# Pruning of semaphore waits across the ACT, DVE and PE programs, with tidied helper conditionals

A Trainium2 kernel in raw Bass, reviewed for correctness before it was run.

## The reference

~~~python
import math
import jax, jax.numpy as jnp
from jax import lax
import numpy as np
D_MODEL = 2048
BATCH = 1
SEQ = 256
DEPTH = 1
N_Q_HEADS = 16
N_KV_HEADS = 4
HEAD_DIM = 64
WINDOW = 128
ATTN_BLOCK = 128
N_BUCKETS = 32
MAX_DISTANCE = 128
GLA_HEADS = 4
GLA_DK = D_MODEL // 2 // GLA_HEADS
GLA_DV = D_MODEL // GLA_HEADS
GLA_LOWRANK = 16
GLA_NORMALIZER = 16.0
GLA_CHUNK = 64
D_FF = 5632
CONV_WIDTH = 3
EPS = 1e-6
NEG_INF = -1e30
ATTN_Q_W = N_Q_HEADS * HEAD_DIM
ATTN_KV_W = N_KV_HEADS * HEAD_DIM
GLA_K_W = GLA_HEADS * GLA_DK
GLA_V_W = GLA_HEADS * GLA_DV
IN_SPLITS = (ATTN_Q_W, ATTN_KV_W, ATTN_KV_W, GLA_K_W, GLA_K_W, GLA_V_W, GLA_V_W, GLA_LOWRANK, D_MODEL, D_MODEL)
D_IN = sum(IN_SPLITS)
kernel_name = "hybrid_swa_sink_gla_convffn_adaln"
def rms_norm(x, gain):
    xf = x.astype(jnp.float32)
    y = xf * lax.rsqrt(jnp.mean(xf * xf, axis=-1, keepdims=True) + EPS)
    return (y * gain.astype(jnp.float32)).astype(x.dtype)
def modulate(h, shift, scale):
    return h * (1 + scale[:, None, :]) + shift[:, None, :]
def t5_bucket(dist):
    max_exact = N_BUCKETS // 2
    d = jnp.maximum(dist, 0)
    large = max_exact + (jnp.log(jnp.maximum(d, 1).astype(jnp.float32) / max_exact)
                         / math.log(MAX_DISTANCE / max_exact) * (N_BUCKETS - max_exact)).astype(jnp.int32)
    large = jnp.minimum(large, N_BUCKETS - 1)
    return jnp.where(d < max_exact, d, large)
def sliding_window_attention(q, k, v, q_gain, k_gain, sinks, rel_bias_table):
    B, S = q.shape[0], q.shape[1]
    nb = S // ATTN_BLOCK
    G = N_Q_HEADS // N_KV_HEADS
    f32 = jnp.float32
    q = rms_norm(q, q_gain)
    k = rms_norm(k, k_gain)
    qb = q.reshape(B, nb, ATTN_BLOCK, N_KV_HEADS, G, HEAD_DIM)
    def band(t):
        tb = t.reshape(B, nb, ATTN_BLOCK, N_KV_HEADS, HEAD_DIM)
        prev = jnp.pad(tb, ((0, 0), (1, 0), (0, 0), (0, 0), (0, 0)))[:, :-1]
        return jnp.concatenate([prev, tb], axis=2)
    kb, vb = band(k), band(v)
    scores = jnp.einsum('bnqhgd,bnkhd->bhgnqk', qb, kb, preferred_element_type=f32) * (HEAD_DIM ** -0.5)
    i = jnp.arange(ATTN_BLOCK)[:, None]
    j = jnp.arange(2 * ATTN_BLOCK)[None, :]
    dist = i + ATTN_BLOCK - j
    in_window = (dist >= 0) & (dist < WINDOW)
    first_block = (jnp.arange(nb) == 0)[:, None, None]
    valid = in_window[None] & ~(first_block & (j < ATTN_BLOCK)[None])
    bias = rel_bias_table[t5_bucket(dist)].astype(f32)
    bias = bias.transpose(2, 0, 1).reshape(N_KV_HEADS, G, 1, ATTN_BLOCK, 2 * ATTN_BLOCK)
    scores = jnp.where(valid, scores + bias, NEG_INF)
    sink = sinks.astype(f32).reshape(N_KV_HEADS, G, 1, 1, 1)
    m = jnp.maximum(jnp.max(scores, axis=-1, keepdims=True), sink)
    p = jnp.exp(scores - m)
    probs = p / (jnp.sum(p, axis=-1, keepdims=True) + jnp.exp(sink - m))
    out = jnp.einsum('bhgnqk,bnkhd->bnqhgd', probs.astype(vb.dtype), vb)
    return out.reshape(B, S, ATTN_Q_W).astype(q.dtype)
def gated_linear_attention(q, k, v, gk_log, out_gate, o_gain):
    B, S = q.shape[0], q.shape[1]
    nc = S // GLA_CHUNK
    C = GLA_CHUNK
    f32 = jnp.float32
    def chunk(t):
        return t.astype(f32).reshape(B, nc, C, GLA_HEADS, t.shape[-1]).transpose(0, 3, 1, 2, 4)
    qc = chunk(q) * (GLA_DK ** -0.5)
    kc = chunk(k)
    vc = chunk(v)
    g = jnp.cumsum(chunk(gk_log), axis=3)
    g_last = g[:, :, :, -1:, :]
    q_dec = qc * jnp.exp(g)
    k_inv = kc * jnp.exp(-g)
    k_to_end = kc * jnp.exp(g_last - g)
    causal = jnp.tril(jnp.ones((C, C), dtype=bool))
    A = jnp.where(causal, jnp.einsum('bhnid,bhnjd->bhnij', q_dec, k_inv), 0.0)
    o_intra = jnp.einsum('bhnij,bhnjv->bhniv', A, vc)
    def step(state, inp):
        qd, kte, vv, decay = inp
        o = jnp.einsum('bhcd,bhdv->bhcv', qd, state)
        state = decay[..., None] * state + jnp.einsum('bhcd,bhcv->bhdv', kte, vv)
        return state, o
    xs = (jnp.moveaxis(q_dec, 2, 0), jnp.moveaxis(k_to_end, 2, 0), jnp.moveaxis(vc, 2, 0),
          jnp.moveaxis(jnp.exp(g_last[:, :, :, 0, :]), 2, 0))
    state0 = jnp.zeros((B, GLA_HEADS, GLA_DK, GLA_DV), f32)
    _, o_inter = lax.scan(step, state0, xs)
    o = o_intra + jnp.moveaxis(o_inter, 0, 2)
    o = o.transpose(0, 2, 3, 1, 4).reshape(B, S, GLA_HEADS, GLA_DV)
    o = rms_norm(o, o_gain) * jax.nn.silu(out_gate.astype(f32))
    return o.reshape(B, S, GLA_V_W).astype(q.dtype)
def conv_ffn(h, w_up, conv_w, conv_b, w_down):
    S = h.shape[1]
    u = h @ w_up
    up = jnp.pad(u, ((0, 0), (CONV_WIDTH - 1, 0), (0, 0)))
    y = conv_b
    for tap in range(CONV_WIDTH):
        y = y + conv_w[tap] * up[:, tap:tap + S]
    a, b = jnp.split(y, 2, axis=-1)
    return (jax.nn.silu(a) * b) @ w_down
def setup_inputs(seed: int = 0) -> dict:
    key = jax.random.key(seed)
    ks = jax.random.split(key, 24)
    f32 = jnp.float32
    L, D = DEPTH, D_MODEL
    def nrm(k, shape, scale):
        return jax.random.normal(k, shape, f32) * scale
    return {
        "x": nrm(ks[0], (BATCH, SEQ, D), 1.0),
        "c": nrm(ks[1], (BATCH, D), 1.0),
        "rel_bias_table": nrm(ks[2], (N_BUCKETS, N_Q_HEADS), 0.5),
        "w_ada": nrm(ks[3], (L, D, 6 * D), D ** -0.5),
        "b_ada": nrm(ks[4], (L, 6 * D), 0.02),
        "norm1_gain": 1.0 + nrm(ks[5], (L, D), 0.02),
        "w_in": nrm(ks[6], (L, D, D_IN), D ** -0.5),
        "q_norm_gain": 1.0 + nrm(ks[7], (L, HEAD_DIM), 0.02),
        "k_norm_gain": 1.0 + nrm(ks[8], (L, HEAD_DIM), 0.02),
        "attn_sinks": nrm(ks[9], (L, N_Q_HEADS), 0.5),
        "w_gk_up": nrm(ks[10], (L, GLA_LOWRANK, GLA_K_W), GLA_LOWRANK ** -0.5),
        "b_gk": nrm(ks[11], (L, GLA_K_W), 0.02),
        "gla_norm_gain": 1.0 + nrm(ks[12], (L, GLA_DV), 0.02),
        "w_branch_attn": nrm(ks[13], (L, ATTN_Q_W, D), ATTN_Q_W ** -0.5),
        "w_branch_gla": nrm(ks[14], (L, GLA_V_W, D), GLA_V_W ** -0.5),
        "w_out": nrm(ks[15], (L, D, D), D ** -0.5),
        "norm2_gain": 1.0 + nrm(ks[16], (L, D), 0.02),
        "w_ffn_up": nrm(ks[17], (L, D, 2 * D_FF), D ** -0.5),
        "ffn_conv_w": nrm(ks[18], (L, CONV_WIDTH, 2 * D_FF), CONV_WIDTH ** -0.5),
        "ffn_conv_b": nrm(ks[19], (L, 2 * D_FF), 0.02),
        "w_ffn_down": nrm(ks[20], (L, D_FF, D), D_FF ** -0.5),
    }
def reference(x, c, rel_bias_table, w_ada, b_ada, norm1_gain, w_in, q_norm_gain, k_norm_gain,
              attn_sinks, w_gk_up, b_gk, gla_norm_gain, w_branch_attn, w_branch_gla, w_out,
              norm2_gain, w_ffn_up, ffn_conv_w, ffn_conv_b, w_ffn_down):
    B, S = x.shape[0], x.shape[1]
    offsets = []
    acc = 0
    for width in IN_SPLITS[:-1]:
        acc += width
        offsets.append(acc)
    c_act = jax.nn.silu(c)
    for l in range(DEPTH):
        mod = c_act @ w_ada[l] + b_ada[l]
        shift1, scale1, gate1, shift2, scale2, gate2 = jnp.split(mod, 6, axis=-1)
        h = modulate(rms_norm(x, norm1_gain[l]), shift1, scale1)
        proj = h @ w_in[l]
        aq, ak, av, gq, gk, gv, gr, glr, ga, gb = jnp.split(proj, offsets, axis=-1)
        y_attn = sliding_window_attention(
            aq.reshape(B, S, N_Q_HEADS, HEAD_DIM),
            ak.reshape(B, S, N_KV_HEADS, HEAD_DIM),
            av.reshape(B, S, N_KV_HEADS, HEAD_DIM),
            q_norm_gain[l], k_norm_gain[l], attn_sinks[l], rel_bias_table)
        gk_log = jax.nn.log_sigmoid((glr @ w_gk_up[l] + b_gk[l]).astype(jnp.float32)) / GLA_NORMALIZER
        y_gla = gated_linear_attention(
            gq.reshape(B, S, GLA_HEADS, GLA_DK),
            gk.reshape(B, S, GLA_HEADS, GLA_DK),
            gv.reshape(B, S, GLA_HEADS, GLA_DV),
            gk_log.reshape(B, S, GLA_HEADS, GLA_DK),
            gr.reshape(B, S, GLA_HEADS, GLA_DV),
            gla_norm_gain[l])
        merged = (jax.nn.sigmoid(ga) * (y_attn @ w_branch_attn[l])
                  + jax.nn.sigmoid(gb) * (y_gla @ w_branch_gla[l]))
        x = x + gate1[:, None, :] * (merged @ w_out[l])
        h2 = modulate(rms_norm(x, norm2_gain[l]), shift2, scale2)
        x = x + gate2[:, None, :] * conv_ffn(h2, w_ffn_up[l], ffn_conv_w[l], ffn_conv_b[l], w_ffn_down[l])
    return x
_drawn_inputs = setup_inputs
def setup_inputs(seed=0):
    import zlib
    import numpy as np
    out = dict(_drawn_inputs(seed))
    spreads = {}
    factors = {'norm1_gain': 5.208,
     'q_norm_gain': 8.0,
     'k_norm_gain': 8.0,
     'attn_sinks': 200.0,
     'b_gk': 8.0,
     'gla_norm_gain': 8.0,
     'norm2_gain': 14.109,
     'ffn_conv_b': 16.573,
     'rel_bias_table': 5.2}
    for name, (base, spread) in spreads.items():
        noise = np.random.default_rng([zlib.crc32(name.encode()), seed]).standard_normal(out[name].shape)
        drawn = base * np.exp(spread * noise) if base else spread * noise
        out[name] = __import__('jax').numpy.asarray(drawn.astype(out[name].dtype))
    for name, factor in factors.items():
        out[name] = (out[name] * factor).astype(out[name].dtype)
    return out
~~~

## The kernel before

This version passed the check below.

Parts that the change does not touch are left out, as marked.

~~~python
from contextlib import ExitStack
import numpy as np
import concourse.bass as bass
from concourse import mybir
F32 = mybir.dt.float32
F32R = mybir.dt.float32r
ALU = mybir.AluOpType
ACT = mybir.ActivationFunctionType
AX = mybir.AxisListType
ds = bass.ds
P = 128
D = 2048
T = 256
KT = D // P
NB = 512
NT = NB // P
HQ, HKV, DH = 16, 4, 64
NBUCKETS, MAXDIST = 32, 128
GH, DK, DV, LR, CH = 4, 256, 512, 16, 64
FF = 5632
FT = FF // P
D_IN = 11792
EPS = 1e-6
NEG = -1e30
MASKED = NEG
C_AQ, C_AKV, C_GQ, C_GV, C_GR, C_GLR = 0, 1024, 1536, 3584, 5632, 7680
C_GA, C_GB = 7696, 9744
SLOTS = 4
AHEAD = 4
ADA_SLOTS = 4
ADA_W = 1024
ADA_COLS = ADA_W // P
U_AKV = 0
U_AQ = 8
U_GQK = 24
U_GV = 56
U_GR = 88
U_MERGE = 120
MERGE_UNITS = 8 + 8 + 4 + 8
U_WOUT = U_MERGE + 4 * MERGE_UNITS
U_UP = U_WOUT + 32
UP_STEPS = FF // NB
U_DOWN = U_UP + 16 * UP_STEPS
DOWN_UNITS = FT // 2
UNITS = U_DOWN + 4 * DOWN_UNITS
# ... lines 46 to 51 left out
class Run:
    def __init__(self, base, i=None, per=0):
        self.base, self.i, self.per = base, i, per
    def at(self, k=0):
        return self.base + k if self.i is None else self.i * self.per + (self.base + k)
    def slot(self, k):
# ... lines 58 to 63 left out
class Own:
    def __init__(self, eng, sem):
        self.eng, self.sem, self.n, self.i, self.per = eng, sem, 0, None, 0
    def __call__(self, instruction):
        instruction.then_inc(self.sem, 1)
        self.n += 1
        self.eng.wait_ge(self.sem, self.n if self.i is None else self.i * self.per + self.n)
    def enter(self, i, per):
        self.i, self.per, self.start = i, per, self.n
# ... lines 73 to 75 left out
def layer(nc, x, c, rel, w_ada, b_ada, g1, w_in, qg, kg, sinks, wgk, bgk, ggla, wba, wbg, wo, g2,
          w_up, conv_w, conv_b, w_dn, onehot, out):
    xs = nc.dram_tensor("x_featuremajor", (P, KT, T), F32, kind="Internal").ap()
# ... lines 79 to 86 left out
    KB = 1024
    base = 16512
    def sb(name, at, shape, dt=F32):
        return nc.alloc_sbuf_tensor_at(name, shape, dt, offset=base + int(at * KB))
    h_hi = sb("h_hi", 0, [P, KT, T], F32R)
# ... lines 92 to 173 left out
    ps = nc.alloc_psum_tensor("ps", [P, 2, NT, T], F32)
    b4 = nc.alloc_psum_tensor("b4", [P, NB], F32)
    b56 = nc.alloc_psum_tensor("b56", [P, NT, T], F32)
    b7 = nc.alloc_psum_tensor("b7", [P, NB], F32)
# ... lines 178 to 180 left out
    V_BADA = vec[:, 0, 0:96]
    V_G1 = vec[:, 0, 96:112]
    V_C = vec[:, 0, 112:128]
    V_G2 = vec[:, 1, 88:104]
    V_BGK = vec[:, 1, 104:112]
    V_GG = vec[:, 1, 112:116]
    V_QG = vec[:, 1, 116:117]
    V_KG = vec[:, 1, 117:118]
    with ExitStack() as ctx:
        def sem(name):
            return ctx.enter_context(nc.semaphore(name))
# ... lines 192 to 235 left out
        def _(sp):
            def load(u, k, src):
                if u.base + k >= SLOTS:
                    sp.wait_ge(lo_done, u.at(k - SLOTS + 1))
                sp.dma_start(stage[:, u.slot(k)], src).then_inc(stage_full[u.slot(k)], 16)
            def load_ada(a, k, kt, col):
                if a.base + k >= ADA_SLOTS:
                    sp.wait_ge(ada_done, a.at(k - ADA_SLOTS + 1))
                src = ada_k[:, kt, col] if isinstance(kt, int) else ada_k[:, ds(kt, 1), col].rearrange("p k n -> p (k n)")
                sp.dma_start(ada[:, a.slot(k)], src).then_inc(ada_full[a.slot(k)], 16)
            def store(b):
                sp.wait_ge(outs_ready, b + 1)
                sp.dma_start(out_t[:, :, b * NB:(b + 1) * NB], outs[:, b % 2]).then_inc(stored, 16)
            def rows(dram, n):
# ... lines 250 to 277 left out
            for b in range(2):
                for k in range(8):
                    load(Run(U_AQ + 8 * b), k, w_in_u[k][:, :, C_AQ + b * NB:C_AQ + (b + 1) * NB])
                if b == 0:
                    sp.wait_ge(k_ready, 1)
                    sp.dma_start(kS[0:DH], kT[DH:P]).then_inc(k_swapped, 16)
                    sp.dma_start(kS[DH:P], kT[0:DH]).then_inc(k_swapped, 16)
            def two_by_two(unit0, views, col0, chunk):
                with sp.Fori(0, 2) as i:
                    for b in range(2):
# ... lines 288 to 326 left out
        def _(pool):
# ... lines 328 to 338 left out
            pool.affine_select(out=bias[:, :, P:2 * P], in_=bias[:, :, P:2 * P], compare_op=ALU.is_ge, fill=MASKED,
                               base=0, pattern=[[0, HQ], [-1, P]], channel_multiplier=1).then_inc(bias_ready, 1)
            pool.wait_ge(bias_ready, 1)
            pool.affine_select(out=bias[:, :, 0:P], in_=bias[:, :, 0:P], compare_op=ALU.is_gt, fill=MASKED,
                               base=0, pattern=[[0, HQ], [1, P]], channel_multiplier=-1).then_inc(bias_ready, 1)
            pool.wait_ge(bias_ready, 2)
            pool.wait_ge(z_sb, 8)
# ... lines 346 to 351 left out
            pool.wait_ge(ps_free[1], 5)
            pool.memset(at[:], 0.0).then_inc(at_zero, 1)
            pool.wait_ge(at_zero, 1)
            for h in range(GH):
# ... lines 356 to 368 left out
        def _(act):
            own = Own(act, act_own)
            def hi(u, k):
                act.wait_ge(stage_full[u.slot(k)], u.landed(k))
                if u.base + k >= SLOTS:
                    act.wait_ge(used, u.at(k - SLOTS + 1))
                act.activation(w_hi[:, u.slot(k)], stage[:, u.slot(k)], ACT.Copy).then_inc(hi_done, 1)
            def rstd_of(dst, src, n):
                own(act.activation(dst, src, ACT.Ln, scale=1.0 / n, bias=eps[:, 0:1]))
                return act.activation(dst, dst, ACT.Exp, scale=-0.5)
            def results_out(b):
                act.wait_ge(y_tr, b + 1)
                if b >= 2:
                    act.wait_ge(stored, 16 * (b - 1))
                act.activation(outs[:, b % 2], b56[:].rearrange("p (a j) t -> p a (j t)", a=2), ACT.Copy).then_inc(outs_ready, 1)
            act.wait_ge(vec_ready, 1)
            act.activation(cact[:], V_C, ACT.Silu).then_inc(cact_ready, 1)
# ... lines 386 to 456 left out
            with act.Fori(0, 2) as i:
                own.enter(i, 2 * 5)
                for k in range(2):
                    n = i * 2 + k
                    u = Run(U_GR + 8 * k, i, 16)
                    hi(u, 4)
                    act.activation(eg[:], lg[:, ds(i * 4 + 2 * k, 2)], ACT.Exp, scale=1 / 16).then_inc(gla_exp, 1)
                    act.activation(en[:], lg[:, ds(i * 4 + 2 * k, 2)], ACT.Exp, scale=-1 / 16).then_inc(gla_exp, 1)
                    hi(u, 5)
                    act.wait_ge(gla_arg, n + 1)
# ... lines 467 to 471 left out
                    act.wait_ge(at_ps, n + 1)
                    own(act.activation(at[0:CH, 0:T], b7[0:CH, 0:T], ACT.Copy))
                    own(act.activation(at[CH:P, CH:T], b7[CH:P, CH:T], ACT.Copy))
                    own(act.activation(at[0:CH, T:T + P], b7[0:CH, T:T + P], ACT.Copy))
                    act.activation(at[CH:P, T + CH:T + P], b7[CH:P, T + CH:T + P], ACT.Copy).then_inc(at_sb, 1)
                    hi(u, 9)
                    act.wait_ge(o_ps, n + 1)
                    act.activation(osq[:], b56[:], ACT.Square).then_inc(osq_done, 1)
                    hi(u, 10)
                    act.wait_ge(oss_ps, n + 1)
                    rstd_of(rsg[:], hi_b4, DV).then_inc(rsg_ready, 1)
                    hi(u, 11)
                    act.wait_ge(used, u.at(8))
                    par = (1 + k) % 2
                    own(act.activation(sil[:], ps[:, par], ACT.Abs))
                    act.activation(sil[:], sil[:], ACT.Exp, scale=-1.0).then_inc(sil_ln, 1)
                    act.wait_ge(sil_ln, i * 4 + (2 * k + 1))
                    act.activation(sil[:], sil[:], ACT.Ln, bias=1.0).then_inc(sil_ln, 1)
                    act.wait_ge(sil_arg, n + 1)
                    act.activation(sil[:], sil[:], ACT.Exp).then_inc(sil_sig, 1)
                    act.wait_ge(yt_ready, n + 1)
                    act.activation(yg_hi[:, ds(i * 8 + 4 * k, 4)], yt[:], ACT.Copy).then_inc(yghi_done, 1)
                own.leave(2)
            with act.Fori(0, 4) as i:
                first = 0
                for b, (units, sig) in enumerate(((8, sig_a), (8, sig_b), (4, None), (8, None))):
                    u = Run(U_MERGE + first, i, MERGE_UNITS)
                    for k in range(AHEAD, units + AHEAD):
                        hi(u, k)
                    if sig is not None:
                        act.wait_ge(used, u.at(units))
                        act.wait_ge(mrg_ready, i)
                        act.activation(sig[:], ps[:, (1 + b) % 2], ACT.Sigmoid).then_inc(ps_free[(1 + b) % 2], 1)
                    first += units
                act.wait_ge(mrg_ready, i + 1)
                act.activation(m_hi[:, ds(i * 4, 4)], mrg[:], ACT.Copy).then_inc(mhi_done, 1)
            with act.Fori(0, 2) as i:
                for b in range(2):
                    u = Run(U_WOUT + 8 * b, i, 16)
                    for k in range(AHEAD, 8 + AHEAD):
                        hi(u, k)
                    act.wait_ge(ps_free[(1 + b) % 2], i + (16 + b))
                    act.wait_ge(x1sum, i * 2 + b)
                    act.activation(xsq2[:], x1[:, ds(i * 8 + 4 * b, 4)], ACT.Square).then_inc(x1sq_done, 1)
            act.wait_ge(n2_sum, 1)
            rstd_of(rs2[:], b7[:, 0:T], D).then_inc(n2_rstd, 1)
            for g in range(4):
                act.wait_ge(h2f, g + 1)
                act.activation(h2_hi[:, 4 * g:4 * g + 4], xr[:], ACT.Copy).then_inc(h2hi_done, 1)
            with act.Fori(0, UP_STEPS) as i:
                for b, cv in enumerate((cva, cvb)):
                    u = Run(U_UP + 8 * b, i, 16)
                    for k in range(AHEAD, 8 + AHEAD):
                        hi(u, k)
                    act.wait_ge(used, u.at(8))
                    act.wait_ge(gf_done, i)
                    for j in range(NT):
                        col = i * NT + (b * FT + j)
                        act.activation(cv[:, j], ps[:, (1 + b) % 2, j], ACT.Identity,
                                       scale=vec[:, 4, ds(col, 1)], bias=vec[:, 1, ds(col, 1)]).then_inc(cv0, 1)
                    if b == 0:
                        act.wait_ge(ps_free[1], i + 18)
                        act.activation(cva[:], cva[:], ACT.Silu).then_inc(sil_done, 1)
                act.wait_ge(gf_done, i + 1)
                act.activation(g_hi[:, ds(i * NT, NT)], cvb[:], ACT.Copy).then_inc(ghi_done, 1)
            for b in range(4):
                u = Run(U_DOWN + b * DOWN_UNITS)
                for k in range(AHEAD, DOWN_UNITS + AHEAD):
                    if u.base + k < UNITS:
                        hi(u, k)
                    if b and k == 8:
                        results_out(b - 1)
            results_out(3)
        @block.vector
        def _(dve):
            own = Own(dve, dve_own)
            TT, TS, STT = dve.tensor_tensor, dve.tensor_scalar, dve.scalar_tensor_tensor
            def lo(u, k):
                dve.wait_ge(hi_done, u.at(k + 1))
                TT(w_lo[:, u.slot(k)], stage[:, u.slot(k)], w_hi[:, u.slot(k)].bitcast(F32), ALU.subtract).then_inc(lo_done, 1)
            def times_c(a, k, kt):
                dve.wait_ge(ada_full[a.slot(k)], a.landed(k))
                dve.wait_ge(ada_done, a.at(k)) if not (a.i is None and a.base + k == 0) else None
                cc = cact[:, kt:kt + 1] if isinstance(kt, int) else cact[:, ds(kt, 1)]
                STT(out=acc[:], in0=ada[:, a.slot(k)], scalar=cc, in1=acc[:], op0=ALU.mult, op1=ALU.add).then_inc(ada_done, 1)
            def clear_acc():
                own(dve.memset(acc[:], 0.0))
            def take_mod(chunk):
                if isinstance(chunk, int):
                    dve.wait_ge(mod_red, chunk + 1)
                    TT(mod[:, 8 * chunk:8 * chunk + 8], modp, V_BADA[:, 8 * chunk:8 * chunk + 8], ALU.add).then_inc(mod_ready, 1)
                else:
                    dve.wait_ge(mod_red, chunk + 1)
                    TT(mod[:, ds(chunk * 8, 8)], modp, vec[:, 0, ds(chunk * 8, 8)], ALU.add).then_inc(mod_ready, 1)
                clear_acc()
            def h_lo_of(g):
                dve.wait_ge(hhi_done, g + 1)
                TT(h_lo[:, 4 * g:4 * g + 4], xT[:, 4 * g:4 * g + 4], h_hi[:, 4 * g:4 * g + 4].bitcast(F32), ALU.subtract).then_inc(h_ready, 1)
            dve.wait_ge(vec_tr, 5)
            own(dve.tensor_copy(vec[:, 0], b56[:, 0, 0:P]))
            dve.tensor_copy(vec[:, 1, 0:118], b56[:, 0, P:P + 118]).then_inc(vec_ready, 1)
            own(dve.tensor_copy(vec[:, 2, 0:88], b56[:, 1, 0:88]))
            own(dve.tensor_copy(vec[:, 3, 0:88], b56[:, 1, P:P + 88]))
            dve.tensor_copy(vec[:, 4, 0:88], b56[:, 2, 0:88]).then_inc(vec_ready, 1)
            clear_acc()
            dve.wait_ge(x_tr, 16)
            dve.tensor_copy(xT[:, 8:10], b4[:].rearrange("p (a t) -> p a t", a=2)).then_inc(xT_dve, 1)
            dve.tensor_copy(xT[:, 10:14], b56[:]).then_inc(xT_dve, 1)
            dve.tensor_copy(xT[:, 14:16], b7[:].rearrange("p (a t) -> p a t", a=2)).then_inc(xT_dve, 1)
# ... lines 581 to 583 left out
            for n in range(64):
                if n and n % KT == 0:
                    take_mod(n // KT - 1)
                times_c(a, n, n % KT)
# ... lines 588 to 601 left out
            take_mod(3)
            dve.wait_ge(mod_ready, 4)
            own(STT(out=a1[:], in0=mod[:, KT:2 * KT], scalar=1.0, in1=V_G1, op0=ALU.add, op1=ALU.mult))
            for g in range(4):
                for j in range(4):
                    kt = 4 * g + j
                    f = TS(xT[:, kt], xT[:, kt], a1[:, kt:kt + 1], mod[:, kt:kt + 1], ALU.mult, ALU.add)
                    if j < 3:
                        own(f)
                    else:
                        f.then_inc(hf_done, 1)
                if g:
# ... lines 614 to 628 left out
            with dve.Fori(0, 2) as i:
                for b in range(2):
                    u = Run(U_GQK + 8 * b, i, 16)
                    a = Run(KT * 4 + 4 * b, i, 8)
                    for k in range(AHEAD, 8 + AHEAD):
                        lo(u, k)
                        if k < 8:
                            times_c(a, k - 4, i * 8 + (4 * b + k - 4))
                    dve.wait_ge(used, u.at(8))
                    TS(gqk[:, ds(i * 8 + 4 * b, 4)], ps[:, (1 + b) % 2], 1.0, None, ALU.mult).then_inc(ps_free[(1 + b) % 2], 1)
            dve.wait_ge(glrT_ps, 2)
            dve.tensor_copy(glrT[:], b4[0:LR, T:2 * T]).then_inc(glrT_sb, 1)
            take_mod(4)
            for g in range(4):
# ... lines 643 to 669 left out
                own(dve.tensor_tensor_scan(lg[:, 2 * g], keep[:], lg[:, 2 * g], 0.0, ALU.mult, ALU.add))
                dve.tensor_tensor_scan(lg[:, 2 * g + 1], keep[:], lg[:, 2 * g + 1], 0.0, ALU.mult, ALU.add).then_inc(lg_ready, 1)
                lo(u, 7)
                times_c(a, 3, 4 * g + 3)
# ... lines 674 to 679 left out
                for k in range(9, 12):
                    lo(u, k)
                dve.wait_ge(used, u.at(8))
                dve.tensor_copy(gv[:, g], ps_tok[:, par]).then_inc(ps_free[par], 1)
                dve.wait_ge(yahi_done, g + 1)
# ... lines 685 to 690 left out
            with dve.Fori(0, 2) as i:
                own.enter(i, 2 * 10)
                for k in range(2):
# ... lines 694 to 700 left out
                    last = cum[:, :, :, CH - 1:CH]
                    qv = gqk[:, ds(i * 4 + 2 * k, 2)]
                    kv = gqk[:, ds(i * 4 + (2 * k + 8), 2)]
                    own(TT(kx[:].rearrange("p t (c j) -> p t c j", j=CH), last[:, :, 0:3].broadcast_to([P, 2, 3, CH]),
                           cum[:, :, 0:3], ALU.subtract))
                    q3 = qx[:].rearrange("p t (c j) -> p t c j", j=CH)
                    own(TT(q3[:, :, 0:3:2], cum[:, :, 2:4], last[:, :, 1:3].broadcast_to([P, 2, 2, CH]), ALU.add))
                    TT(q3[:, :, 1:2], q3[:, :, 2:3], last[:, :, 1:2].broadcast_to([P, 2, 1, CH]), ALU.add).then_inc(gla_arg, 1)
                    lo(u, 5)
                    times_c(a, 1, i * 8 + (4 * k + 1))
# ... lines 711 to 720 left out
                    for q in range(8, 12):
                        lo(u, q)
                    dve.wait_ge(rsg_ready, n + 1)
                    for j in range(NT):
                        own(STT(out=yt[:, j], in0=b56[:, j], scalar=V_GG[:, j:j + 1], in1=rsg[:], op0=ALU.mult, op1=ALU.mult))
# ... lines 726 to 729 left out
                    dve.wait_ge(ps_free[par], i + (6 + k))
                    TT(yt[:], yt[:], sil[:], ALU.mult).then_inc(yt_ready, 1)
                    dve.wait_ge(yghi_done, n + 1)
                    TT(yg_lo[:, ds(i * 8 + 4 * k, 4)], yt[:], yg_hi[:, ds(i * 8 + 4 * k, 4)].bitcast(F32), ALU.subtract).then_inc(yg_ready, 1)
                own.leave(2)
            take_mod(6)
            with dve.Fori(0, 4) as i:
                own.enter(i, 1)
                a = Run(KT * 7, i, KT)
                kt = 0
                first = 0
                for b, (units, extra) in enumerate(((8, (1, 1, 1, 2)), (8, (1, 1, 1, 2)), (4, ()), (8, (1, 2, 1, 2)))):
                    u = Run(U_MERGE + first, i, MERGE_UNITS)
                    par = (1 + b) % 2
                    for k in range(AHEAD, units + AHEAD):
                        lo(u, k)
                        for _ in range(extra[k - 4] if k < 8 and extra else 0):
                            times_c(a, kt, kt)
                            kt += 1
                    if b >= 2:
                        dve.wait_ge(used, u.at(units))
                        dve.wait_ge(ps_free[par], i * 2 + (6 + b))
                        if b == 2:
                            dve.wait_ge(mhi_done, i)
                            TT(mrg[:], ps[:, par], sig_a[:], ALU.mult).then_inc(ps_free[par], 1)
                        else:
                            TT(mrg2[:], ps[:, par], sig_b[:], ALU.mult).then_inc(ps_free[par], 1)
                            dve.wait_ge(ps_free[1], i * 2 + 9)
                            dve.wait_ge(ps_free[0], i * 2 + 10)
                            TT(mrg[:], mrg[:], mrg2[:], ALU.add).then_inc(mrg_ready, 1)
                            dve.wait_ge(mhi_done, i + 1)
                            TT(m_lo[:, ds(i * 4, 4)], mrg[:], m_hi[:, ds(i * 4, 4)].bitcast(F32), ALU.subtract).then_inc(m_done, 1)
                    first += units
                dve.wait_ge(mod_red, i + 8)
                TT(mod[:, ds(i * 8 + 56, 8)], modp, vec[:, 0, ds(i * 8 + 56, 8)], ALU.add).then_inc(mod_ready, 1)
                clear_acc()
                own.n -= 0
                own.leave(4)
            own(dve.memset(sqsum[:], 0.0))
            dve.wait_ge(x_back, 16)
            dve.wait_ge(mod_ready, 11)
            with dve.Fori(0, 2) as i:
                own.enter(i, 2 * 4)
                for b in range(2):
                    par = (1 + b) % 2
                    u = Run(U_WOUT + 8 * b, i, 16)
                    a = Run(KT * 11 + 4 * b, i, 8)
                    for k in range(AHEAD, 8 + AHEAD):
                        lo(u, k)
                        if k < 8:
                            times_c(a, k - 4, i * 8 + (4 * b + k - 4))
                    dve.wait_ge(used, u.at(8))
                    for j in range(NT):
                        xt = x1[:, ds(i * 8 + (4 * b + j), 1)]
                        f = STT(out=xt, in0=ps[:, par, j:j + 1], scalar=mod[:, ds(i * 8 + (32 + 4 * b + j), 1)], in1=xt, op0=ALU.mult, op1=ALU.add)
                        if j < NT - 1:
                            own(f)
                        else:
                            f.then_inc(ps_free[par], 1)
                    dve.wait_ge(x1sq_done, i * 2 + (b + 1))
                    own(dve.tensor_reduce(sqpart[:], xsq2[:].rearrange("p a t -> p t a"), AX.X, ALU.add))
                    TT(sqsum[:], sqsum[:], sqpart[:], ALU.add).then_inc(x1sum, 1)
                own.leave(2)
            take_mod(11)
            dve.wait_ge(mod_ready, 12)
            own(STT(out=a2[:], in0=mod[:, 4 * KT:5 * KT], scalar=1.0, in1=V_G2, op0=ALU.add, op1=ALU.mult))
            dve.wait_ge(n2_rstd, 1)
            for g in range(4):
# ... lines 798 to 800 left out
                for j in range(4):
                    kt = 4 * g + j
                    f = TS(xr[:, j], xr[:, j], a2[:, kt:kt + 1], mod[:, 3 * KT + kt:3 * KT + kt + 1], ALU.mult, ALU.add)
                    if j < 3:
                        own(f)
                    else:
                        f.then_inc(h2f, 1)
                dve.wait_ge(h2hi_done, g + 1)
                TT(h2_lo[:, 4 * g:4 * g + 4], xr[:], h2_hi[:, 4 * g:4 * g + 4].bitcast(F32), ALU.subtract).then_inc(h2_ready, 1)
            with dve.Fori(0, UP_STEPS) as i:
                own.enter(i, 2 * (NT * 2 - 1))
                for b, cv in enumerate((cva, cvb)):
# ... lines 813 to 816 left out
                    for j in range(NT):
                        col = i * NT + (b * FT + j)
                        dve.wait_ge(cv0, i * 8 + (4 * b + 2 * (j // 2) + 2))
                        own(STT(out=cv[:, j, 1:T], in0=ps[:, par, j, 0:T - 1], scalar=vec[:, 3, ds(col, 1)], in1=cv[:, j, 1:T], op0=ALU.mult, op1=ALU.add))
                        f = STT(out=cv[:, j, 2:T], in0=ps[:, par, j, 0:T - 2], scalar=vec[:, 2, ds(col, 1)], in1=cv[:, j, 2:T], op0=ALU.mult, op1=ALU.add)
                        if j < 3:
                            own(f)
                        else:
                            f.then_inc(ps_free[par], 1)
                dve.wait_ge(ps_free[0], i + 19)
                dve.wait_ge(sil_done, i + 1)
                TT(cvb[:], cva[:], cvb[:], ALU.mult).then_inc(gf_done, 1)
                dve.wait_ge(ghi_done, i + 1)
                TT(g_lo[:, ds(i * NT, NT)], cvb[:], g_hi[:, ds(i * NT, NT)].bitcast(F32), ALU.subtract).then_inc(g_ready, 1)
                own.leave(UP_STEPS)
            for b in range(4):
                par = (1 + b) % 2
                u = Run(U_DOWN + b * DOWN_UNITS)
                for k in range(AHEAD, DOWN_UNITS + AHEAD):
                    if u.base + k < UNITS:
                        lo(u, k)
                dve.wait_ge(used, u.at(DOWN_UNITS))
                dve.wait_ge(y_tr, b - 1) if b >= 2 else None
                dve.wait_ge(g_ready, UP_STEPS) if b == 0 else None
                for j in range(NT):
                    kt = 4 * b + j
                    f = STT(out=ytmp[:, par, j], in0=ps[:, par, j], scalar=mod[:, 5 * KT + kt:5 * KT + kt + 1], in1=x1[:, kt], op0=ALU.mult, op1=ALU.add)
                f.then_inc(ps_free[par], 1)
        @block.tensor
        def _(pe):
            def mm(out, lhsT, rhs, start, stop=False):
                return pe.matmul(out, lhsT, rhs, start=start, stop=stop, skip_group_check=True)
            def unit(u, k, par, xh, xl, last, kind="feature"):
                pe.wait_ge(lo_done, u.at(k + 1))
                s = u.slot(k)
                for q in range(2):
                    kt = 2 * k + q
                    end = last and q == 1
                    if kind in ("feature", "keys+values"):
                        for j in range(NT if kind == "feature" else 2):
                            cols = slice(j * P, (j + 1) * P)
                            o = ps[:, par, j]
                            mm(o, w_hi[:, s, q, cols], xh[:, kt], kt == 0 and j % 2 == 0)
                            mm(o, w_hi[:, s, q, cols], xl[:, kt], False)
                            f = mm(o, w_lo[:, s, q, cols], xh[:, kt], False, end)
                    if kind == "keys+values":
                        for t in range(2):
                            o = ps[:, par, 2 + t]
                            tok = slice(t * P, (t + 1) * P)
                            mm(o, xh[:, kt, tok], w_hi[:, s, q, T:2 * T], kt == 0 and t == 0)
                            mm(o, xl[:, kt, tok], w_hi[:, s, q, T:2 * T], False)
                            f = mm(o, xh[:, kt, tok], w_lo[:, s, q, T:2 * T], False, end)
                    if kind == "token":
                        for t in range(2):
                            o = ps_tok[:, par, t]
                            tok = slice(t * P, (t + 1) * P)
                            mm(o, xh[:, kt, tok], w_hi[:, s, q], kt == 0)
                            mm(o, xl[:, kt, tok], w_hi[:, s, q], False)
                            f = mm(o, xh[:, kt, tok], w_lo[:, s, q], False, end)
                f.then_inc(used, 1)
            def free(par, n):
                pe.wait_ge(ps_free[par], n)
            def reduce_mod(chunk):
                pe.wait_ge(ada_done, (chunk + 1) * KT)
                pe.wait_ge(mod_ready, chunk) if not (isinstance(chunk, int) and chunk == 0) else None
                for j in range(ADA_COLS):
                    f = mm(b4[:, j:j + 1], acc[:, j * P:(j + 1) * P], ones[:, 0:1], True, True)
                f.then_inc(mod_red, 1)
            pe.wait_ge(consts, 1)
            pe.wait_ge(vec_in, 16 * 14)
            for n, r in enumerate((P, 118, 88, 88, 88)):
                dst = b56[:, n // 2, (n % 2) * P:(n % 2) * P + r]
                pe.transpose(dst, vrows[0:r, n, :], ident[0:r, 0:r]).then_inc(vec_tr, 1)
            pe.wait_ge(x_in, 16)
            for kt in range(KT):
                if kt < 8:
                    dst = ps[:, kt // 4, kt % 4]
                elif kt < 10:
                    dst = b4[:, (kt - 8) * T:(kt - 7) * T]
                elif kt < 14:
                    dst = b56[:, kt - 10]
                else:
                    dst = b7[:, (kt - 14) * T:(kt - 13) * T]
                if kt == 8:
# ... lines 901 to 917 left out
            pe.wait_ge(snk_ready, 1)
            for chunk in range(4):
                reduce_mod(chunk)
            def head_sums(b):
                pe.wait_ge(qk_sq, b + 1)
# ... lines 923 to 927 left out
            for b in range(3):
# ... lines 929 to 931 left out
                for k in range(8):
                    if b == 0 and k % 2 == 0:
                        pe.wait_ge(h_ready, k // 2 + 1)
                    unit(u, k, b % 2, h_hi, h_lo, k == 7, "keys+values" if b == 0 else "feature")
                    if b and k == 0:
                        head_sums(b - 1)
            pe.wait_ge(wgl_ready, 1)
            pe.wait_ge(mod_ready, 4)
            for t in range(2):
                tok = slice(t * P, (t + 1) * P)
# ... lines 942 to 967 left out
            for g in range(4):
# ... lines 969 to 972 left out
                else:
                    pe.wait_ge(mod_ready, 5)
                for t in range(NT):
                    half = t % 2
                    rows = slice(DH * half, DH * (half + 1))
                    q = qT[rows, 2 * g + t // 2]
                    kk = (kT if g % 2 == half else kS)[rows, g // 2]
                    mm(b56[:, 2 * half + t // 2], q[:, P:2 * P], kk, True, True)
                    o = b7[:, (t // 2) * P:(t // 2 + 1) * P] if half == 0 else b4[:, T + (t // 2) * P:T + (t // 2 + 1) * P]
                    f = mm(o, q[:, 0:P], kk[:, 0:P], True, True)
                f.then_inc(scored, 1)
# ... lines 984 to 1004 left out
            with pe.Fori(0, 2) as i:
                for b in range(2):
# ... lines 1007 to 1010 left out
                    for k in range(4):
                        unit(u, k, par, h_hi, h_lo, False)
                    pe.wait_ge(gla_ready, n + 1)
                    lo64, hi64 = slice(0, CH), slice(CH, P)
                    for rows, c0, w, keys, k0, queries, q0 in (
                            (lo64, 0, CH, ki, 0, qd, 0), (lo64, CH, CH, kx, 0, qd, CH), (lo64, 2 * CH, 2 * CH, kx, 0, qx, 0),
                            (lo64, T, CH, ki, 2 * CH, qd, 2 * CH), (lo64, T + CH, CH, kx, 2 * CH, qd, 3 * CH),
                            (hi64, CH, CH, ki, CH, qd, CH), (hi64, 2 * CH, CH, kx, CH, qd, 2 * CH), (hi64, 3 * CH, CH, kx, CH, qx, 2 * CH),
                            (hi64, T + CH, CH, ki, 3 * CH, qd, 3 * CH)):
                        for q in range(2):
                            f = mm(b7[rows, c0:c0 + w], keys[:, q, k0:k0 + CH], queries[:, q, q0:q0 + w], q == 0, q == 1)
                    f.then_inc(at_ps, 1)
                    for k in range(4, 6):
                        unit(u, k, par, h_hi, h_lo, False)
                    pe.wait_ge(at_ready, i * 4 + (2 * b + 2))
                    pe.wait_ge(yt_ready, n)
                    pe.wait_ge(gvh_ready, n + 1)
                    for j in range(NT):
                        cols = slice(j * P, (j + 1) * P)
                        mm(b56[:, j], gvh[:, 0, cols], at[:, 0:T], j % 2 == 0)
                        f = mm(b56[:, j, P:T], gvh[:, 1, cols], at[:, T:T + P], False, True)
                    f.then_inc(o_ps, 1)
                    unit(u, 6, par, h_hi, h_lo, False)
                    pe.wait_ge(osq_done, n + 1)
                    pe.wait_ge(mod_ready, 6)
                    pe.wait_ge(rsg_ready, n)
                    for j in range(NT):
                        f = mm(hi_b4, ones[:], osq[:, j], j == 0, j == NT - 1)
                    f.then_inc(oss_ps, 1)
                    unit(u, 7, par, h_hi, h_lo, True)
            pe.wait_ge(rsg_ready, 4)
            reduce_mod(6)
            pe.wait_ge(yg_ready, 4)
            with pe.Fori(0, 4) as i:
                first = 0
                for b, (units, xh, xl) in enumerate(((8, h_hi, h_lo), (8, h_hi, h_lo), (4, ya_hi, ya_lo), (8, yg_hi, yg_lo))):
                    par = (1 + b) % 2
                    u = Run(U_MERGE + first, i, MERGE_UNITS)
                    free(par, i * 2 + (7 + (b + 1) // 2))
                    for k in range(units):
                        unit(u, k, par, xh, xl, k == units - 1)
                    first += units
                pe.wait_ge(ada_done, i * KT + 8 * KT)
                pe.wait_ge(mod_ready, i + 7)
                for j in range(ADA_COLS):
                    f = mm(b4[:, j:j + 1], acc[:, j * P:(j + 1) * P], ones[:, 0:1], True, True)
                f.then_inc(mod_red, 1)
            with pe.Fori(0, 2) as i:
                for b in range(2):
# ... lines 1060 to 1068 left out
            reduce_mod(11)
            pe.wait_ge(x1sum, 4)
            mm(b7[:, 0:T], ones[:], sqsum[:], True, True).then_inc(n2_sum, 1)
            with pe.Fori(0, UP_STEPS) as i:
                for b in range(2):
                    par = (1 + b) % 2
                    u = Run(U_UP + 8 * b, i, 16)
                    free(par, i + (17 + b))
                    for k in range(8):
                        if b == 0 and k % 2 == 0:
                            pe.wait_ge(h2_ready, k // 2 + 1)
                        unit(u, k, par, h2_hi, h2_lo, k == 7)
            with pe.Fori(0, 2) as i:
                for b in range(2):
                    par = (1 + b) % 2
                    u = Run(U_DOWN + DOWN_UNITS * b, i, 2 * DOWN_UNITS)
                    free(par, i + (28 + b))
                    for k in range(DOWN_UNITS):
                        if b == 0 and k % 2 == 0:
                            pe.wait_ge(g_ready, k // 2 + 1)
                        unit(u, k, par, g_hi, g_lo, k == DOWN_UNITS - 1)
                    pe.wait_ge(ps_free[par], i + (29 + b))
                    pe.wait_ge(outs_ready, i * 2 + b)
                    for t in range(2):
                        for j in range(NT):
                            f = pe.transpose(b56[:, 2 * t + j // 2, (j % 2) * P:(j % 2 + 1) * P],
                                             ytmp[:, par, j, t * P:(t + 1) * P], ident[:])
                    f.then_inc(y_tr, 1)
_INS = ["x", "c", "rel_bias_table", "w_ada", "b_ada", "norm1_gain", "w_in", "q_norm_gain", "k_norm_gain",
        "attn_sinks", "w_gk_up", "b_gk", "gla_norm_gain", "w_branch_attn", "w_branch_gla", "w_out",
        "norm2_gain", "w_ffn_up", "ffn_conv_w", "ffn_conv_b", "w_ffn_down"]
def kernel(**inputs):
    import concourse.bacc as bacc
    from concourse.bass_utils import run_bass_kernel_spmd
    nc = bacc.Bacc("TRN2", target_bir_lowering=False, num_devices=1)
    arrays = {f"in_{name}": np.ascontiguousarray(inputs[name]) for name in _INS}
    arrays["in_onehot"] = one_hot_distances()
    args = [nc.dram_tensor(n, a.shape, mybir.dt.from_np(a.dtype), kind="ExternalInput").ap() for n, a in arrays.items()]
    out = nc.dram_tensor("out", (1, T, D), F32, kind="ExternalOutput").ap()
# ... lines 1108 to 1111 left out
~~~

## The change

The edit removes waits the author considers already implied by an earlier wait on the same engine or by a chain through other semaphores. They are in the GLA, merge, w_out, FFN-up and FFN-down phases. It also drops the register-chunk branch of `take_mod`, since every chunk is a Python integer, rewrites conditional expressions as plain `if`s, and deletes a no-op on `own.n`. The arithmetic, the data movement and every increment stay as they were.

~~~diff
--- before.py
+++ after.py
@@ -499,9 +499,8 @@
                     for k in range(AHEAD, units + AHEAD):
                         hi(u, k)
                     if sig is not None:
                         act.wait_ge(used, u.at(units))
-                        act.wait_ge(mrg_ready, i)
                         act.activation(sig[:], ps[:, (1 + b) % 2], ACT.Sigmoid).then_inc(ps_free[(1 + b) % 2], 1)
                     first += units
                 act.wait_ge(mrg_ready, i + 1)
                 act.activation(m_hi[:, ds(i * 4, 4)], mrg[:], ACT.Copy).then_inc(mhi_done, 1)
@@ -510,9 +509,8 @@
                     u = Run(U_WOUT + 8 * b, i, 16)
                     for k in range(AHEAD, 8 + AHEAD):
                         hi(u, k)
                     act.wait_ge(ps_free[(1 + b) % 2], i + (16 + b))
-                    act.wait_ge(x1sum, i * 2 + b)
                     act.activation(xsq2[:], x1[:, ds(i * 8 + 4 * b, 4)], ACT.Square).then_inc(x1sq_done, 1)
             act.wait_ge(n2_sum, 1)
             rstd_of(rs2[:], b7[:, 0:T], D).then_inc(n2_rstd, 1)
             for g in range(4):
@@ -523,9 +521,8 @@
                     u = Run(U_UP + 8 * b, i, 16)
                     for k in range(AHEAD, 8 + AHEAD):
                         hi(u, k)
                     act.wait_ge(used, u.at(8))
-                    act.wait_ge(gf_done, i)
                     for j in range(NT):
                         col = i * NT + (b * FT + j)
                         act.activation(cv[:, j], ps[:, (1 + b) % 2, j], ACT.Identity,
                                        scale=vec[:, 4, ds(col, 1)], bias=vec[:, 1, ds(col, 1)]).then_inc(cv0, 1)
@@ -550,20 +547,17 @@
                 dve.wait_ge(hi_done, u.at(k + 1))
                 TT(w_lo[:, u.slot(k)], stage[:, u.slot(k)], w_hi[:, u.slot(k)].bitcast(F32), ALU.subtract).then_inc(lo_done, 1)
             def times_c(a, k, kt):
                 dve.wait_ge(ada_full[a.slot(k)], a.landed(k))
-                dve.wait_ge(ada_done, a.at(k)) if not (a.i is None and a.base + k == 0) else None
+                if a.base + k:
+                    dve.wait_ge(ada_done, a.at(k))
                 cc = cact[:, kt:kt + 1] if isinstance(kt, int) else cact[:, ds(kt, 1)]
                 STT(out=acc[:], in0=ada[:, a.slot(k)], scalar=cc, in1=acc[:], op0=ALU.mult, op1=ALU.add).then_inc(ada_done, 1)
             def clear_acc():
                 own(dve.memset(acc[:], 0.0))
             def take_mod(chunk):
-                if isinstance(chunk, int):
-                    dve.wait_ge(mod_red, chunk + 1)
-                    TT(mod[:, 8 * chunk:8 * chunk + 8], modp, V_BADA[:, 8 * chunk:8 * chunk + 8], ALU.add).then_inc(mod_ready, 1)
-                else:
-                    dve.wait_ge(mod_red, chunk + 1)
-                    TT(mod[:, ds(chunk * 8, 8)], modp, vec[:, 0, ds(chunk * 8, 8)], ALU.add).then_inc(mod_ready, 1)
+                dve.wait_ge(mod_red, chunk + 1)
+                TT(mod[:, 8 * chunk:8 * chunk + 8], modp, V_BADA[:, 8 * chunk:8 * chunk + 8], ALU.add).then_inc(mod_ready, 1)
                 clear_acc()
             def h_lo_of(g):
                 dve.wait_ge(hhi_done, g + 1)
                 TT(h_lo[:, 4 * g:4 * g + 4], xT[:, 4 * g:4 * g + 4], h_hi[:, 4 * g:4 * g + 4].bitcast(F32), ALU.subtract).then_inc(h_ready, 1)
@@ -749,9 +743,8 @@
                     if b >= 2:
                         dve.wait_ge(used, u.at(units))
                         dve.wait_ge(ps_free[par], i * 2 + (6 + b))
                         if b == 2:
-                            dve.wait_ge(mhi_done, i)
                             TT(mrg[:], ps[:, par], sig_a[:], ALU.mult).then_inc(ps_free[par], 1)
                         else:
                             TT(mrg2[:], ps[:, par], sig_b[:], ALU.mult).then_inc(ps_free[par], 1)
                             dve.wait_ge(ps_free[1], i * 2 + 9)
@@ -762,9 +755,8 @@
                     first += units
                 dve.wait_ge(mod_red, i + 8)
                 TT(mod[:, ds(i * 8 + 56, 8)], modp, vec[:, 0, ds(i * 8 + 56, 8)], ALU.add).then_inc(mod_ready, 1)
                 clear_acc()
-                own.n -= 0
                 own.leave(4)
             own(dve.memset(sqsum[:], 0.0))
             dve.wait_ge(x_back, 16)
             dve.wait_ge(mod_ready, 11)
@@ -835,9 +827,10 @@
                 for k in range(AHEAD, DOWN_UNITS + AHEAD):
                     if u.base + k < UNITS:
                         lo(u, k)
                 dve.wait_ge(used, u.at(DOWN_UNITS))
-                dve.wait_ge(y_tr, b - 1) if b >= 2 else None
+                if b >= 2:
+                    dve.wait_ge(y_tr, b - 1)
                 dve.wait_ge(g_ready, UP_STEPS) if b == 0 else None
                 for j in range(NT):
                     kt = 4 * b + j
                     f = STT(out=ytmp[:, par, j], in0=ps[:, par, j], scalar=mod[:, 5 * KT + kt:5 * KT + kt + 1], in1=x1[:, kt], op0=ALU.mult, op1=ALU.add)
@@ -877,9 +870,10 @@
             def free(par, n):
                 pe.wait_ge(ps_free[par], n)
             def reduce_mod(chunk):
                 pe.wait_ge(ada_done, (chunk + 1) * KT)
-                pe.wait_ge(mod_ready, chunk) if not (isinstance(chunk, int) and chunk == 0) else None
+                if chunk:
+                    pe.wait_ge(mod_ready, chunk)
                 for j in range(ADA_COLS):
                     f = mm(b4[:, j:j + 1], acc[:, j * P:(j + 1) * P], ones[:, 0:1], True, True)
                 f.then_inc(mod_red, 1)
             pe.wait_ge(consts, 1)
@@ -1022,9 +1016,8 @@
                     f.then_inc(at_ps, 1)
                     for k in range(4, 6):
                         unit(u, k, par, h_hi, h_lo, False)
                     pe.wait_ge(at_ready, i * 4 + (2 * b + 2))
-                    pe.wait_ge(yt_ready, n)
                     pe.wait_ge(gvh_ready, n + 1)
                     for j in range(NT):
                         cols = slice(j * P, (j + 1) * P)
                         mm(b56[:, j], gvh[:, 0, cols], at[:, 0:T], j % 2 == 0)
@@ -1032,9 +1025,8 @@
                     f.then_inc(o_ps, 1)
                     unit(u, 6, par, h_hi, h_lo, False)
                     pe.wait_ge(osq_done, n + 1)
                     pe.wait_ge(mod_ready, 6)
-                    pe.wait_ge(rsg_ready, n)
                     for j in range(NT):
                         f = mm(hi_b4, ones[:], osq[:, j], j == 0, j == NT - 1)
                     f.then_inc(oss_ps, 1)
                     unit(u, 7, par, h_hi, h_lo, True)
@@ -1087,9 +1079,8 @@
                         if b == 0 and k % 2 == 0:
                             pe.wait_ge(g_ready, k // 2 + 1)
                         unit(u, k, par, g_hi, g_lo, k == DOWN_UNITS - 1)
                     pe.wait_ge(ps_free[par], i + (29 + b))
-                    pe.wait_ge(outs_ready, i * 2 + b)
                     for t in range(2):
                         for j in range(NT):
                             f = pe.transpose(b56[:, 2 * t + j // 2, (j % 2) * P:(j % 2 + 1) * P],
                                              ytmp[:, par, j, t * P:(t + 1) * P], ident[:])
~~~

## The check

The check is the build for the chip, then a run in the instruction-level simulator with its race detector on. The run must end, and the outputs must be finite and agree with the reference within bounds. The ways it can end:

A. it passes
B. a data race: two accesses to the same memory (SBUF, PSUM or DRAM) that nothing orders, a PSUM bank conflict among them
C. a semaphore race: a wait that different increments can meet, or an increment or clear that is not ordered with a wait and can change what the wait sees
D. deadlock or hang: instructions wait on each other for ever, whether the build finds the cycle, the simulator stops, or the run times out
E. NaN or inf turns up in an output or on the way
F. wrong values: finite, but they differ from the reference by more than the check allows
G. a read of memory that was never written or still holds another tile's data, or an access out of bounds
H. the build refuses the kernel: no space, an operand or instruction that the hardware rules do not allow, or a check of the builder such as low-precision accumulation
I. the chip stops the program with an error

## The review, before the run

No increment changes, so no remaining wait can become unreachable. The risk is a lost ordering. At trip 0 every deleted wait had threshold 0, so only later trips matter.

**FFN-down, `pe.wait_ge(outs_ready, i * 2 + b)` (least trusted).**
- PE transposes block m into `b56`. ACT's `results_out(m-1)` reads `b56`. The direct edge is gone.
- ACT issues `results_out(b - 1)` at `k == 8` of block b, then `hi(u, 9)` to `hi(u, 21)` of the same block. For b=3 the guard `u.base + k < UNITS` still admits k up to 21.
- PE transposes only after unit 21, which waits `lo_done`. That `lo` waits `hi_done` for unit 21, and that `hi` follows the `b56` read on ACT.
- Traced this way, the chain takes a later ACT completion to imply the earlier one. The Trainium skill's PSUM page calls the ScalarE and VectorE queues strict FIFO.
- The version before already relied on this on DVE. Four `ytmp` STTs carry one `f.then_inc(ps_free[par], 1)`. The `g_lo` read of `cvb` has no wait on `g_ready` before ACT rewrites `cvb` on the next trip. Both passed.

**GLA, `pe.wait_ge(yt_ready, n)`.**
- It protected `b56` from PE's write at n while DVE's four `yt` STTs of n-1 read it.
- Each of those STTs is wrapped in `own`, so DVE waits for its completion.
- DVE then issues `lo(u, 5)` of iteration n. PE runs `for k in range(4, 6): unit(...)` first, and unit 5 waits `lo_done >= u.at(6)`, which is that `lo`. Ordered.
- The `lo`s run ahead for units 8..11 come before the STTs and would not have sufficed. Units 4 and 5 are not run ahead.
- ACT's `Square` read of `b56` at n-1 is covered by PE's own `osq_done` wait at n-1.

**GLA, `pe.wait_ge(rsg_ready, n)`.**
- It protected `hi_b4` from being rewritten during ACT's Ln read of n-1.
- That Ln is under `own` in `rstd_of`. ACT's `Square` of n comes later, and PE still waits `osq_done >= n + 1`. Ordered, so no bank 4 conflict.

**Transitive users of these two PE waits.**
- ACT's rewrites of `sil` and `rsg` are covered by its own `yt_ready, n + 1` wait.
- `b7` at n+1 is covered by `at_ready` of n, which follows ACT's copies out of `b7`.

**w_out, `act.wait_ge(x1sum, i * 2 + b)`.**
- It protected `xsq2` from ACT's rewrite while DVE's `tensor_reduce` reads the previous half.
- ACT still waits `ps_free[(1 + b) % 2] >= i + (16 + b)`: 16 and 17 for parity 1, 17 and 18 for parity 0. These are this half's last STT, consistent with PE's `free(par, i + (17 + b))` afterwards.
- That STT follows `own(dve.tensor_reduce(...))`. Ordered. `own` counts 4 per half, matching `2 * 4`.

**Waits repeated at a trip boundary.**
- Merge ACT `mrg_ready, i`: the previous trip ended with `mrg_ready, i + 1`, the same value. `sig_a` and `sig_b` are safe.
- Merge DVE `mhi_done, i`: the previous trip waited `mhi_done, i + 1` before `m_lo`.
- FFN-up ACT `gf_done, i`: the previous trip waited `gf_done, i + 1` before `g_hi`.

**Helpers.**
- `times_c`: `a.base + k` is zero only for the first of the 64 unrolled steps. Visible looped bases are `KT * 4` and above, so the same waits are emitted.
- `take_mod` and `reduce_mod`: visible calls pass Python integers. The merge loop writes its register version inline. A register call in a hidden line would break the build, but nothing visible suggests one.
- The `if b >= 2` rewrite and the removed `own.n -= 0` change nothing.

**Semaphore races.** `ps_free` has increments from both ACT and DVE. They remain serialised by PE's `free` and `used`, and neither changed.

**Numerics, shapes, initialisation.** Operands and instruction order on each engine are unchanged.

Chances: A 92%, B 5%, C 1%, D 0.5%, E 0.2%, F 0.5%, G 0.2%, H 0.5%, I 0.1%.

Forecast: A

## The result

The version passed the check.

## Which parts matter

Each of these was run through the same check:

- the change without its part at lines 527 to 554 (from `act.wait_ge(gf_done, i)`) of the kernel before: passed the check
- the change without its part at lines 560 to 753 (from `if isinstance(chunk, int):`) of the kernel before: passed the check
- the change without its part at lines 881 to 1026 (from `pe.wait_ge(mod_ready, chunk) if not (isinstance(chunk, int) and chunk `) of the kernel before: passed the check

## Why

The change removes waits and keeps every increment. It holds because each removed wait repeats an order that another line still gives. The places below go from the longest chain to the shortest.

**`b56` in FFN-down** (`pe.wait_ge(outs_ready, i * 2 + b)` removed).
- ACT reads `b56` for block b-1 in `results_out(b - 1)`, issued at `k == 8` of block b. Then it issues `hi(u, 9)` and later ones.
- PE transposes block b only after unit 21, since `DOWN_UNITS` is 22. That unit waits `lo_done` at `u.at(22)`, and the matching `lo` waits `hi_done` at `u.at(22)`. That `hi` stands after the read in ACT order.
- For b=3 the guard `u.base + k < UNITS` still admits k up to 21, so the chain exists in the last block too.
- Traced this way, the chain uses ACT completing in order; SP's `store(b - 1)` also waits `outs_ready`, before SP issues the load of unit 21 that `hi(u, 21)` waits for, so PE depends on the copy itself as well.
- Reading out at `k == 21`, with SP's `store` moved there as well, would break it in the last block, where the last `hi` that PE depends on would precede the read, and PE could overwrite `b56` under ACT (not run). In blocks 1 and 2 PE's `ps_free` wait follows DVE's `lo(u, 25)`, whose `hi` would still stand after the read.

**`b56` in GLA** (`pe.wait_ge(yt_ready, n)` removed).
- DVE's four reads at n-1 are wrapped in `own`, so they are complete before DVE issues `lo(u, 5)` of n. PE's unit 5 waits for that `lo` and runs before the `b56` matmuls.
- Units 0 to 3 would not prove this, because their `lo`s are issued at n-1 ahead of the reads.
- ACT's `Square` read at n-1 is covered by PE's `osq_done` wait at n-1.

**`hi_b4`** (`pe.wait_ge(rsg_ready, n)` removed).
- The Ln that reads it is under `own` in `rstd_of`. ACT issues the next `Square` later, and PE still waits `pe.wait_ge(osq_done, n + 1)`.
- After the loop no further `Square` that raises `osq_done` can be seen, and `pe.wait_ge(rsg_ready, 4)` was kept there.

**`xsq2`** (`act.wait_ge(x1sum, i * 2 + b)` removed).
- ACT waits `ps_free[(1 + b) % 2]` at `i + (16 + b)`. The merge loop starts at 7 (parity 1) and 8 (parity 0) and adds 2 per trip for four trips, giving 15 and 16.
- The halves of w_out then raise them to 16, 17, 17 and 18, exactly the values waited for. Each is raised by that half's last STT, after `own(dve.tensor_reduce(...))` of the previous half.
- A threshold one lower would be met before that half's STTs, and `x1` would race (not run). `xsq2` would still be ordered, because `hi(u, 11)` waits `used` through unit 7 of the half, whose `lo` DVE issues after the previous half's reduce.

**Same value, same engine.** `mrg_ready, i` and `gf_done, i` on ACT and `mhi_done, i` on DVE repeat the `i + 1` wait made late in the previous trip.

**Helpers.** `if a.base + k:` drops the wait only at a zero sum, and the looped `Run`s that `times_c` can be seen to take start at `KT * 4` or higher. A looped `Run` with base 0 would lose its wait at k=0 on every trip. Visible `take_mod` and `reduce_mod` calls pass Python integers.

**What the runs settle.** The full change passed. So did three versions that restored the `gf_done` and `times_c` part, the `take_mod` to `mhi_done` part, and the `reduce_mod` to `yt_ready` part. All four runs lack the removed waits on `mrg_ready`, `x1sum`, `rsg_ready` and `outs_ready`. They show that the removals are accepted together. They do not show which surviving line orders each pair, since no surviving wait was taken out. Chains through left-out lines, such as those that raise `gla_ready` and `at_ready`, are not settled.

## On a chip

No chip run is shown. As traced above, the FFN-down order on `b56` uses a later ScalarE completion to imply that an earlier copy has finished reading; SP's wait on `outs_ready` ahead of unit 21's load gives the same order. The Trainium skill's page "PSUM — Partial Sum Buffer" calls the ScalarE queue strict FIFO and says a TensorE write meeting a ScalarE read in one bank and quadrant raises an error, but it does not test this particular chain.

## The review in hindsight

The forecast was right. The deciding step was following `outs_ready` through unit 21, `lo` and `hi` back to the `k == 8` readout, with the last block's guard checked. Telling the run-ahead `lo`s from `lo(u, 5)` in GLA mattered equally, because counting units 0 to 3 as proof would have been a false closure. The `ps_free` values for w_out were stated and match a full count from the merge loop.

One sentence is inaccurate: "At trip 0 every deleted wait had threshold 0, so only later trips matter." In trip 0 of the two-half loops the second half has threshold 1: `x1sum, i * 2 + b` with b=1, and the GLA and FFN-down waits likewise. The argument that followed compared each half with the one before it, so the slip cost nothing. As a filter it would have skipped a real case.

The review leaned on ACT order for `b56` and supported it with `cvb`, where the passing version already lacked a wait on `g_ready` before ACT's next rewrite. That precedent is about DVE's completion order, so it supports the reasoning by analogy and is not evidence about ACT.

## What to carry to other kernels

When a wait is deleted, name the accesses it ordered and look for a remaining wait whose increment comes after the earlier one, by actual count. Then say what makes that earlier access complete first, since being issued earlier on the same engine is not by itself proof. Work issued ahead of its phase proves nothing about a read that comes later in program order, so check which unit's increment is being waited for. In loops with inner halves, count thresholds per half rather than per outer trip. Runs in which several removals pass together do not show which surviving wait carries each order.
